# Reordering of the head section of a short-convolution block kernel (transposes, formed operands, plain products) and its use of PSUM banks

A Trainium2 kernel in Tile, reviewed for correctness before it was run.

## The reference

~~~python
import math
import jax, jax.numpy as jnp
from jax import lax
import numpy as np
D_MODEL = 1024
BATCH = 1
SEQ = 1024
DEPTH = 1
CHUNK = 64
N_MIXERS = 2
EXPAND = 2
D_INNER = EXPAND * D_MODEL
SC_WIDTH = 3
SSD_HEAD_DIM = 64
SSD_HEADS = D_INNER // SSD_HEAD_DIM
SSD_GROUPS = 8
SSD_HPG = SSD_HEADS // SSD_GROUPS
SSD_STATE = 128
SSD_CONV = 4
SSD_XBC = D_INNER + 2 * SSD_GROUPS * SSD_STATE
SSD_IN = D_INNER + SSD_XBC + SSD_HEADS
N_SC_LAYERS = (DEPTH + N_MIXERS - 1) // N_MIXERS
N_SSD_LAYERS = DEPTH // N_MIXERS
EPS = 1e-6
kernel_name = "hybrid_shortconv_ssd_sandwich"
def rms_norm(x, g):
    xf = x.astype(jnp.float32)
    y = xf * lax.rsqrt(jnp.mean(xf * xf, axis=-1, keepdims=True) + EPS)
    return (y * g.astype(jnp.float32)).astype(x.dtype)
def causal_dwconv(u, w):
    width, ch = w.shape
    return lax.conv_general_dilated(
        u, w[:, None, :].astype(u.dtype), window_strides=(1,),
        padding=[(width - 1, 0)], dimension_numbers=("NWC", "WIO", "NWC"),
        feature_group_count=ch)
def short_conv_mixer(u, w_in, conv_w, w_out):
    z, bg, cg, v = jnp.split(u @ w_in.astype(u.dtype), 4, axis=-1)
    y = bg * causal_dwconv(cg * v, conv_w) * jax.nn.silu(z)
    return y @ w_out.astype(u.dtype)
def ssd_chunked(x, dt, a, bm, cm):
    bsz, seqlen = x.shape[0], x.shape[1]
    nc = seqlen // CHUNK
    x = x.astype(jnp.float32).reshape(bsz, nc, CHUNK, SSD_GROUPS, SSD_HPG, SSD_HEAD_DIM)
    dt = dt.reshape(bsz, nc, CHUNK, SSD_GROUPS, SSD_HPG)
    a = a.reshape(SSD_GROUPS, SSD_HPG)
    bm = bm.astype(jnp.float32).reshape(bsz, nc, CHUNK, SSD_GROUPS, SSD_STATE)
    cm = cm.astype(jnp.float32).reshape(bsz, nc, CHUNK, SSD_GROUPS, SSD_STATE)
    a_cum = jnp.cumsum(dt * a, axis=2)
    xdt = x * dt[..., None]
    ac = jnp.moveaxis(a_cum, 2, -1)
    seg = ac[..., :, None] - ac[..., None, :]
    mask = jnp.tril(jnp.ones((CHUNK, CHUNK), dtype=bool))
    decay = jnp.exp(jnp.where(mask, seg, -jnp.inf))
    cb = jnp.einsum("bclgn,bcsgn->bcgls", cm, bm)
    y_diag = jnp.einsum("bcgkls,bcsgkp->bclgkp", cb[:, :, :, None] * decay, xdt)
    decay_states = jnp.exp(a_cum[:, :, -1:] - a_cum)
    states = jnp.einsum("bclgn,bclgk,bclgkp->bcgkpn", bm, decay_states, xdt)
    chunk_decay = jnp.exp(a_cum[:, :, -1])
    def step(h, inp):
        s, d = inp
        return h * d[..., None, None] + s, h
    h0 = jnp.zeros((bsz, SSD_GROUPS, SSD_HPG, SSD_HEAD_DIM, SSD_STATE), jnp.float32)
    _, h_prev = lax.scan(step, h0, (jnp.moveaxis(states, 1, 0), jnp.moveaxis(chunk_decay, 1, 0)))
    h_prev = jnp.moveaxis(h_prev, 0, 1)
    y_off = jnp.einsum("bclgn,bcgkpn,bclgk->bclgkp", cm, h_prev, jnp.exp(a_cum))
    return (y_diag + y_off).reshape(bsz, seqlen, SSD_HEADS, SSD_HEAD_DIM)
def ssd_mixer(u, w_in, conv_w, conv_b, dt_bias, a_log, d_skip, norm_w, w_out):
    bsz, seqlen, _ = u.shape
    proj = u @ w_in.astype(u.dtype)
    z = proj[..., :D_INNER]
    xbc = proj[..., D_INNER:D_INNER + SSD_XBC]
    dt_raw = proj[..., D_INNER + SSD_XBC:]
    xbc = jax.nn.silu(causal_dwconv(xbc, conv_w) + conv_b.astype(u.dtype))
    gn = SSD_GROUPS * SSD_STATE
    xs = xbc[..., :D_INNER]
    bm = xbc[..., D_INNER:D_INNER + gn]
    cm = xbc[..., D_INNER + gn:]
    dt = jax.nn.softplus(dt_raw.astype(jnp.float32) + dt_bias.astype(jnp.float32))
    a = -jnp.exp(a_log.astype(jnp.float32))
    y = ssd_chunked(xs, dt, a, bm, cm)
    y = y + d_skip.astype(jnp.float32)[:, None] * xs.astype(jnp.float32).reshape(
        bsz, seqlen, SSD_HEADS, SSD_HEAD_DIM)
    yg = (y.reshape(bsz, seqlen, D_INNER) * jax.nn.silu(z.astype(jnp.float32)))
    yg = yg.reshape(bsz, seqlen, SSD_GROUPS, D_INNER // SSD_GROUPS)
    yg = yg * lax.rsqrt(jnp.mean(yg * yg, axis=-1, keepdims=True) + EPS)
    yg = yg.reshape(bsz, seqlen, D_INNER) * norm_w.astype(jnp.float32)
    return yg.astype(u.dtype) @ w_out.astype(u.dtype)
def setup_inputs(seed: int = 0) -> dict:
    key = jax.random.key(seed)
    ks = jax.random.split(key, 16)
    f32 = jnp.float32
    x = jax.random.normal(ks[0], (BATCH, SEQ, D_MODEL), f32)
    pre_norm = 1.0 + 0.02 * jax.random.normal(ks[1], (DEPTH, D_MODEL), f32)
    post_norm = 1.0 + 0.02 * jax.random.normal(ks[2], (DEPTH, D_MODEL), f32)
    sc_w_in = jax.random.normal(ks[3], (N_SC_LAYERS, D_MODEL, 4 * D_INNER), f32) * D_MODEL ** -0.5
    sc_conv_w = jax.random.normal(ks[4], (N_SC_LAYERS, SC_WIDTH, D_INNER), f32) * SC_WIDTH ** -0.5
    sc_w_out = jax.random.normal(ks[5], (N_SC_LAYERS, D_INNER, D_MODEL), f32) * D_INNER ** -0.5
    ssd_w_in = jax.random.normal(ks[6], (N_SSD_LAYERS, D_MODEL, SSD_IN), f32) * D_MODEL ** -0.5
    ssd_conv_w = jax.random.normal(ks[7], (N_SSD_LAYERS, SSD_CONV, SSD_XBC), f32) * SSD_CONV ** -0.5
    ssd_conv_b = 0.01 * jax.random.normal(ks[8], (N_SSD_LAYERS, SSD_XBC), f32)
    dt0 = jnp.exp(jax.random.uniform(ks[9], (N_SSD_LAYERS, SSD_HEADS), f32,
                                     math.log(1e-3), math.log(1e-1)))
    ssd_dt_bias = dt0 + jnp.log(-jnp.expm1(-dt0))
    ssd_a_log = jnp.log(jax.random.uniform(ks[10], (N_SSD_LAYERS, SSD_HEADS), f32, 1.0, 16.0))
    ssd_d_skip = 1.0 + 0.1 * jax.random.normal(ks[11], (N_SSD_LAYERS, SSD_HEADS), f32)
    ssd_norm = 1.0 + 0.02 * jax.random.normal(ks[12], (N_SSD_LAYERS, D_INNER), f32)
    ssd_w_out = jax.random.normal(ks[13], (N_SSD_LAYERS, D_INNER, D_MODEL), f32) * D_INNER ** -0.5
    return {"x": x, "pre_norm": pre_norm, "post_norm": post_norm,
            "sc_w_in": sc_w_in, "sc_conv_w": sc_conv_w, "sc_w_out": sc_w_out,
            "ssd_w_in": ssd_w_in, "ssd_conv_w": ssd_conv_w, "ssd_conv_b": ssd_conv_b,
            "ssd_dt_bias": ssd_dt_bias, "ssd_a_log": ssd_a_log, "ssd_d_skip": ssd_d_skip,
            "ssd_norm": ssd_norm, "ssd_w_out": ssd_w_out}
def reference(x, pre_norm, post_norm, sc_w_in, sc_conv_w, sc_w_out, ssd_w_in, ssd_conv_w,
              ssd_conv_b, ssd_dt_bias, ssd_a_log, ssd_d_skip, ssd_norm, ssd_w_out):
    h = x
    for i in range(DEPTH):
        u = rms_norm(h, pre_norm[i])
        j = i // N_MIXERS
        if i % N_MIXERS == 0:
            m = short_conv_mixer(u, sc_w_in[j], sc_conv_w[j], sc_w_out[j])
        else:
            m = ssd_mixer(u, ssd_w_in[j], ssd_conv_w[j], ssd_conv_b[j], ssd_dt_bias[j],
                          ssd_a_log[j], ssd_d_skip[j], ssd_norm[j], ssd_w_out[j])
        h = h + rms_norm(m, post_norm[i])
    return h
_drawn_inputs = setup_inputs
def setup_inputs(seed=0):
    import zlib
    import numpy as np
    out = dict(_drawn_inputs(seed))
    spreads = {}
    factors = {}
    for name, (base, spread) in spreads.items():
        noise = np.random.default_rng([zlib.crc32(name.encode()), seed]).standard_normal(out[name].shape)
        drawn = base * np.exp(spread * noise) if base else spread * noise
        out[name] = __import__('jax').numpy.asarray(drawn.astype(out[name].dtype))
    for name, factor in factors.items():
        out[name] = (out[name] * factor).astype(out[name].dtype)
    return out
~~~

## The kernel before

This version deadlocked:

~~~text
DeadlockException: Deadlock detected!
Tile f_7_1_422 (needed by I-424, InstTensorScalarPtr from kernel.py::470) is waiting for a slot of tag 'bank' of pool 'psum' (bufs=8); all of that tag's slots are held by f_7_0_421, f_8_0_409, f_8_1_410, pk_0_1_363, pk_1_1_368, pk_4_1_353, pk_5_1_358, pp_2_0_373.
If the tiles on a line above must be live at the same time, raise bufs= for their tag or give some of them another tag.
  line 829, in kernel: with tile.TileContext(nc) as tc:
~~~

~~~python
from contextlib import ExitStack
import concourse.bass as bass
import concourse.tile as tile
from concourse import mybir
from concourse.masks import make_identity
from concourse._compat import with_exitstack
F32 = mybir.dt.float32
F32R = mybir.dt.float32r
BF16 = mybir.dt.bfloat16
AF = mybir.ActivationFunctionType
ALU = mybir.AluOpType
EPS = 1e-6
WARM = 14
@with_exitstack
def kernel_body(
    ctx: ExitStack,
    tc: tile.TileContext,
    x: bass.AP,
    pre_norm: bass.AP,
    post_norm: bass.AP,
    w_in: bass.AP,
    conv_w: bass.AP,
    w_out: bass.AP,
    out: bass.AP,
):
    nc = tc.nc
    P = 128
    _, L, D = x.shape
    CI = w_out.shape[1]
    NT = L // P
    NK = D // P
    NC = CI // P
    HB = 512
    NE = D // HB
    TAPS = conv_w.shape[1]
    KH = NK // 2
    KG = 4
    FC = 2 * P
    TH = NT // 2
    Z, BG, CG, V = 0, 1, 2, 3
    assert L == 2 * HB and D == 2 * HB and NK == NT == 8
    xf = x.rearrange("b l d -> (b l) d")
    of = out.rearrange("b l d -> (b l) d")
    wiv = w_in[0].rearrange("(k p) n -> p k n", p=P)
    wov = w_out[0].rearrange("(c p) n -> p c n", p=P)
    const = ctx.enter_context(tc.tile_pool(name="const", bufs=1))
    small = ctx.enter_context(tc.tile_pool(name="small", bufs=2))
    up = ctx.enter_context(tc.tile_pool(name="up", bufs=18))
    raw = ctx.enter_context(tc.tile_pool(name="raw", bufs=6))
    psum = ctx.enter_context(tc.tile_pool(name="psum", bufs=8, space=bass.MemoryType.PSUM))
    dram = ctx.enter_context(tc.tile_pool(name="dram", bufs=1, space=bass.MemoryType.DRAM))
    ctx.enter_context(tc.manual_schedule())
    def bank(name):
        return psum.tile([P, HB], F32, tag="bank", name=name)
    def flat(t):
        return t.rearrange("p a b -> p (a b)")
    eps_t = const.tile([P, 1], F32, tag="eps_t", name="eps_t")
    cw = const.tile([P, TAPS * NC], F32, tag="cw", name="cw")
    CH = NC // 2
    SK = {"c": 0, "e": 1, "f": 2, "d": 3}
    TK = {"d": 0, "e": 1, "g": 2, "c": 3}
    y_d = dram.tile([P, NC, L], F32, tag="y_d", name="y_d")
    s_d = dram.tile([P, 4, CH, HB], F32, tag="s_d", name="s_d")
    t_d = dram.tile([P, 4, CH, HB], F32, tag="t_d", name="t_d")
    def rstd_start(ss, name, n=1):
        sd = small.tile([P, n], F32, tag=f"sd{n}", name=f"sd_{name}")
        nc.scalar.activation(sd, ss, AF.Sqrt, bias=eps_t)
        return sd, ss, name, n
    def rstd_finish(started, more=EPS):
        sd, ss, name, n = started
        def col(tag):
            return small.tile([P, n], F32, tag=f"{tag}{n}", name=f"{tag}_{name}")
        ve, r0, nt, hr, rs = (col(tag) for tag in ("ve", "r0", "nt", "hr", "rs"))
        nc.vector.tensor_scalar(ve, ss, more, None, op0=ALU.add)
        nc.vector.reciprocal(r0, sd)
        nc.vector.tensor_scalar(hr, r0, -0.5, None, op0=ALU.mult)
        if n == 1:
            nc.vector.scalar_tensor_tensor(nt, r0, ve, r0, op0=ALU.mult, op1=ALU.mult)
        else:
            nc.vector.tensor_mul(nt, r0, r0)
            nc.vector.tensor_mul(nt, nt, ve)
        nc.vector.scalar_tensor_tensor(rs, nt, 3.0, hr, op0=ALU.subtract, op1=ALU.mult)
        return rs
    GROUPS = [(c, ty) for c in range(NC) for ty in (CG, V, Z, BG)]
    FIRST = GROUPS[:4]
    TRIPLES = [GROUPS[n : n + 3] for n in range(4, len(GROUPS), 3)]
    COLS = [(1, 2, 0) if t % 4 in (0, 3) else (2, 1, 0) if t % 4 == 1 else (2, 0, 1) for t in range(len(TRIPLES))]
    def new_u(name):
        return up.tile([P, 2, 2, HB], F32R, tag="u", name=name)
    def fetch_w(c, ty):
        t = raw.tile([P, KG, FC], F32, tag="raw", name=f"raw_{c}_{ty}")
        c0 = ty * CI + c * P
        nc.sync.dma_start(t.rearrange("p g (k n) -> p (g k) n", k=2), wiv[:, :, c0 : c0 + P])
        return t
    def split(src, hi, lo):
        nc.scalar.copy(hi, src)
        nc.vector.tensor_sub(lo, src, hi.bitcast(F32))
    def pass3(ps, hi, lo, u, kk, first, last):
        nc.tensor.matmul(ps, lo, u[:, 0, kk], start=first, stop=False, skip_group_check=True)
        nc.tensor.matmul(ps, hi, u[:, 1, kk], start=False, stop=False, skip_group_check=True)
        nc.tensor.matmul(ps, hi, u[:, 0, kk], start=False, stop=last, skip_group_check=True)
    CHAINS = {"X": (1, 5, 18, 11, 10, 12, 19), "Y": (9, 3, 17, 4, 15, 16), "V": (7, 8, 14), "Z": (6, 2), "W": (0, 13)}
    CHAIN = {i: (ch, j == 0) for ch, of_chain in CHAINS.items() for j, i in enumerate(of_chain)}
    ORDER = (7, 9, 1, 8, 3, 5, 14, 17, 18, 6, 4, 11, 0, 15, 16, 10, 2, 13, 12, 19)
    READS = {
        7: (((0, 0), -1), ((2, 0), -1)),
        9: (((0, 0), -1),),
        1: (((1, 1), 1),),
        3: (((1, 0), 1),),
        5: (((1, 0), 1),),
        14: (((1, 0), 1),),
        17: (((2, 0), -1),),
        18: (((0, 0), -1),),
        6: (((2, 1), 1),),
        4: (((2, 1), -1),),
        11: (((2, 0), -1),),
        16: (((1, 1), 1),),
        10: (((2, 1), -1),),
        2: (((2, 0), 1),),
        13: (((0, 0), 1),),
        19: (((0, 1), -1),),
    }
    LAST = {(1, 0): 14, (1, 1): 16, (2, 1): 10, (2, 0): 2, (0, 0): 13, (0, 1): 19}
    UNIT = {1: "21", 3: "30", 14: "10", 13: "10", 18: "00", 15: "11", 12: "11"}
    U = {}
    ws, es, wf, banks = {}, {}, {}, {}
    def fetch_triple(t):
        if t < len(TRIPLES):
            for j, g in zip(COLS[t], TRIPLES[t]):
                ws[t, j] = fetch_w(*g)
    def sums(t, steps):
        if t >= len(TRIPLES):
            return
        w0, w1, w2 = (ws[t, j] for j in range(3))
        if t not in es:
            es[t] = EP[t % 2].tile([P, 6, FC], F32, tag="e", name=f"e_{t}")
        e = es[t]
        add, sub = nc.gpsimd.tensor_add, nc.gpsimd.tensor_sub
        todo = {
            0: lambda: (add(w2[:, 0], w2[:, 0], w2[:, 1]), add(w2[:, 2], w2[:, 1], w2[:, 2])),
            1: lambda: sub(e[:, 0:2], w2[:, 0::2], w0[:, 0::2]),
            2: lambda: sub(e[:, 2], e[:, 1], w0[:, 3]),
            3: lambda: add(w1[:, 2], w2[:, 2], w1[:, 2]),
            4: lambda: sub(e[:, 3], w1[:, 2], w1[:, 0]),
            5: lambda: (sub(w0[:, 2], e[:, 3], w0[:, 2]), sub(w0[:, 0], e[:, 3], w0[:, 0])),
            6: lambda: sub(w0[:, 2], w0[:, 2], w0[:, 3]),
            7: lambda: sub(e[:, 4], w2[:, 1], w2[:, 3]),
            8: lambda: sub(e[:, 5], e[:, 4], w1[:, 3]),
            9: lambda: add(w2[:, 3], w1[:, 3], w2[:, 3]),
            10: lambda: sub(w1[:, 3], w1[:, 3], e[:, 2]),
            11: lambda: sub(w2[:, 3], e[:, 0], w2[:, 3]),
            12: lambda: sub(e[:, 3], e[:, 5], w1[:, 0]),
            13: lambda: add(w1[:, 0], w1[:, 0], w1[:, 1]),
            14: lambda: sub(e[:, 2], e[:, 0], w0[:, 3]),
            15: lambda: sub(w0[:, 3], w0[:, 3], w0[:, 1]),
        }
        for s in steps:
            todo[s]()
    UNITS = {
        "A": ((7, "w2", 2), (1, "w0", 2)),
        "B": ((9, "e", 2), (5, "e", 3)),
        "C": ((8, "w1", 2), (3, "w1", 3)),
        "D": ((14, "w1", 1), (18, "w0", 0)),
        "E": ((17, "e", 5), (6, "w2", 3)),
        "F": ((4, "e", 4), (15, "w1", 0)),
        "G": ((11, "e", 0), (0, "e", 1)),
        "H": ((16, "e", 3), (13, "w0", 1)),
        "I": ((10, "w2", 0), (2, "w2", 1)),
        "J": ((12, "w0", 3), (19, "e", 2)),
    }
    lows = []
    def run_lows():
        while lows:
            lows.pop(0)()
    def split_w(t, unit):
        if t >= len(TRIPLES):
            return
        at = {"w0": ws[t, 0], "w1": ws[t, 1], "w2": ws[t, 2], "e": es[t]}
        x = wp.tile([P, 2, 2 * FC], F32R, tag="w", name=f"w{unit}_{t}", bufs=5)
        ps = bank(f"w{unit}_{t}")
        (i, a, m), (j, b, n) = UNITS[unit]
        if a == b and n == m + 1:
            src = flat(at[a][:, m : n + 1])
            nc.scalar.copy(ps, src)
            nc.scalar.copy(x[:, 0], src)
        else:
            nc.scalar.copy(ps[:, :FC], at[a][:, m])
            nc.scalar.copy(ps[:, FC:], at[b][:, n])
            nc.scalar.copy(x[:, 0], ps)
        lows.append(lambda: nc.vector.tensor_sub(x[:, 1], ps, x[:, 0].bitcast(F32)))
        wf[t, i], wf[t, j] = (x, 0), (x, FC)
    def product(t, i):
        ch, first = CHAIN[i]
        if first:
            banks[t, ch] = bank(f"p{ch}_{t}")
        x, off = wf.pop((t, i))
        for kk in range(2):
            s = slice(off + kk * P, off + (kk + 1) * P)
            pass3(banks[t, ch], x[:, 0, s], x[:, 1, s], U[i], kk, first and kk == 0, kk == 1)
    acc, gts = {}, {}
    def tap(c, j):
        i = j * NC + c
        return cw[:, i : i + 1]
    def wide(pool, tag, name):
        return pool.tile([P, TAPS - 1 + HB], F32, tag=tag, name=name, bufs=5)
    def inner(t):
        return t[:, TAPS - 1 :]
    def target(c, ty, h):
        if ty == CG:
            t = gts[c, h] = wide(tmp, "gc", f"g_{c}_{h}")
            if h == 0:
                nc.gpsimd.memset(t[:, : TAPS - 1], 0.0)
        elif c == 1 and (ty, h) != (Z, 1):
            t = wide(tmp, "gc", f"gc_{c}_{ty}_{h}")
        else:
            t = wide(snp, "sn", f"sn_{c}_{ty}_{h}")
        return inner(t)
    now, have, waiting = [0], {}, []
    def run_due(at_once=False):
        moved = True
        while moved:
            moved = False
            for item in list(waiting):
                needs, gives, delay, do = item
                if all(n in have for n in needs):
                    if at_once or now[0] >= max(have[n] + delay.get(n[1], 0) for n in needs):
                        waiting.remove(item)
                        do()
                        have[gives] = now[0]
                        moved = True
    def when(needs, gives, delay, do):
        waiting.append((needs, gives, delay, do))
    def cv_of(c, h):
        return inner(gts[c, h])
    taps = {}
    def first_tap(c, h):
        taps[c, h] = bank(f"cv_{c}_{h}")
        nc.scalar.activation(taps[c, h], gts[c, h][:, :HB], AF.Copy, scale=tap(c, 0))
    def other_taps(c, h):
        ps = taps.pop((c, h))
        for j in range(1, TAPS):
            g = gts[c, h][:, j : j + HB]
            nc.vector.scalar_tensor_tensor(g if j == TAPS - 1 else ps, g, tap(c, j), ps, op0=ALU.mult, op1=ALU.add)
    def pad(c):
        nc.gpsimd.tensor_copy(gts[c, 1][:, : TAPS - 1], gts[c, 0][:, HB:])
    def gate_g(c, h, src, sign, direct):
        g = cv_of(c, h)
        if direct:
            nc.vector.scalar_tensor_tensor(g, src, float(sign), g, op0=ALU.mult, op1=ALU.mult)
        else:
            nc.gpsimd.tensor_mul(g, src, g)
        if h == 0:
            pad(c)
    def gate_y(c, h, src, sign, direct):
        cv = cv_of(c, h)
        if direct:
            nc.vector.scalar_tensor_tensor(cv, src, float(sign), cv, op0=ALU.mult, op1=ALU.mult)
        else:
            nc.vector.tensor_mul(cv, cv, src)
        y_half(c, h, cv)
    def use(c, ty, h, src, sign=1, direct=False):
        if ty == CG:
            assert not direct
            have[c, "cg", h] = now[0]
        elif ty == V:
            have[c, "v", h] = now[0]
            before = [(c, "cg", 0), (c, "cg", 1)] + ([(c, "g", 0)] if h else [])
            when([(c, "v", h)] + before, (c, "g", h), {}, lambda: gate_g(c, h, src, sign, direct))
            when([(c, "g", h)], (c, "t1", h), {"g": 2 if direct else 3}, lambda: first_tap(c, h))
            when([(c, "t1", h)], (c, "cv", h), {"t1": 2}, lambda: other_taps(c, h))
        elif ty == Z:
            t = target(c, ty, h) if direct else src
            nc.scalar.activation(t, src, AF.Silu, scale=float(sign))
            have[c, "silu", h] = now[0]
            when([(c, "cv", h), (c, "silu", h)], (c, "z", h), {"cv": 1, "silu": 1}, lambda: nc.gpsimd.tensor_mul(cv_of(c, h), cv_of(c, h), t))
        else:
            have[c, "bg", h] = now[0]
            when([(c, "z", h), (c, "bg", h)], (c, "y", h), {"z": 3}, lambda: gate_y(c, h, src, sign, direct))
    def read(t, i):
        ps = banks[t, CHAIN[i][0]]
        for (col, h), sign in READS.get(i, ()):
            c, ty = TRIPLES[t][COLS[t].index(col)]
            if (col, h) == (0, 1):
                use(c, ty, h, ps, sign, direct=True)
                continue
            if (t, col, h) not in acc:
                a = acc[t, col, h] = target(c, ty, h)
                if sign > 0:
                    nc.scalar.copy(a, ps)
                else:
                    nc.scalar.mul(a, ps, -1.0)
                continue
            a = acc[t, col, h]
            if sign > 0:
                nc.vector.tensor_add(a, ps, a)
            else:
                nc.vector.tensor_sub(a, a, ps)
            if LAST[col, h] == i:
                use(c, ty, h, acc.pop((t, col, h)))
    def more(dst, src):
        nc.gpsimd.dma_start(dst, src, accum_op=ALU.add)
    later = []
    def after(do):
        later.append((now[0] + 6, do))
    def run_later():
        if later and later[0][0] <= now[0]:
            later.pop(0)[1]()
    def y_half(c, h, cv):
        j = c % CH
        y = y_d[:, c, h * HB : (h + 1) * HB]
        s = {i: s_d[:, SK[i], j] for i in SK}
        if c < CH:
            if h == 0:
                nc.sync.dma_start(s["d"], cv)
                nc.sync.dma_start(s["c"], cv)
                nc.sync.dma_start(y, cv)
            else:
                nc.sync.dma_start(s["e"], cv)
                after(lambda: more(s["d"], s["e"]))
        else:
            if h == 0:
                nc.sync.dma_start(s["f"], cv)
            nc.sync.dma_start(y, cv)
            if h == 1:
                after(lambda: more(s["e"], y))
                after(lambda: more(s["c"], s["e"]))
                after(lambda: more(s["f"], s["c"]))
    def fetch_t(j):
        for i, k, e in (("e", 0, 0), ("d", 0, 1), ("c", 1, 1), ("g", 1, 0)):
            nc.sync.dma_start(t_d[:, TK[i], j], wov[:, k * CH + j, e * HB : (e + 1) * HB])
    def add_t(j, step):
        if step == 0:
            more(t_d[:, TK["e"], j], wov[:, j, HB:])
            more(t_d[:, TK["d"], j], wov[:, CH + j, HB:])
        elif step == 1:
            more(t_d[:, TK["c"], j], t_d[:, TK["e"], j])
        else:
            more(t_d[:, TK["g"], j], t_d[:, TK["c"], j])
    nc.gpsimd.memset(eps_t, EPS)
    mixed = ExitStack()
    snp = mixed.enter_context(tc.tile_pool(name="snp", bufs=1, reuse_waits="tile"))
    EP = {0: mixed.enter_context(tc.tile_pool(name="ep0", bufs=1, reuse_waits="tile"))}
    head = ExitStack()
    hp = head.enter_context(tc.tile_pool(name="head", bufs=1, reuse_waits="tile"))
    idle = hp.tile([P, P], F32, tag="idle", name="idle")
    nc.vector.memset(idle, 0.0)
    ident = hp.tile([P, P], F32, tag="ident", name="ident")
    make_identity(nc, ident)
    xa = hp.tile([P, TH, D], F32, tag="xa", name="xa")
    xb = hp.tile([P, TH, D], F32, tag="xb", name="xb")
    xs = [xa[:, t] for t in range(TH)] + [xb[:, t] for t in range(TH)]
    rows = hp.tile([P, 2 + TH, P], F32, tag="rows", name="rows")
    grow, cw_rows = rows[:NK, 0], rows[: TAPS * NC, 1]
    junk_v = new_u("junk_v")
    junk = up.tile([P, D], F32, tag="u", name="junk")
    sq = small.tile([P, NT], F32, tag="sq", name="sq", bufs=1)
    gcol = small.tile([P, NK], F32, tag="gcol", name="gcol", bufs=1)
    gneg = small.tile([P, NK], F32, tag="gneg", name="gneg", bufs=1)
    dg = rows[:, 2:]
    def load_x(t):
        nc.sync.dma_start(xs[t], xf[t * P : (t + 1) * P, :])
    nc.scalar.dma_start(grow, pre_norm.rearrange("a (k p) -> (a k) p", p=P))
    for t in range(TH):
        load_x(t)
    wg = {}
    warm = small.tile([P, 1], F32, tag="sd1", name="warm")
    nc.scalar.activation(warm, eps_t, AF.Sqrt)
    pw = bank("pw")
    def stir(n):
        for _ in range(n):
            nc.tensor.matmul(pw[:, :P], idle, idle, start=True, stop=True, skip_group_check=True)
    def square(t):
        nc.scalar.activation(junk, xs[t], AF.Square, scale=D ** -0.5, accum_out=sq[:, t : t + 1])
    def square_v(t):
        nc.vector.scalar_tensor_tensor(
            flat(junk_v[:, 0]), xs[t], 1.0 / D, xs[t], op0=ALU.mult, op1=ALU.mult, accum_out=sq[:, t : t + 1]
        )
    def pre_rstd(ts):
        return rstd_finish(rstd_start(sq[:, ts[0] : ts[-1] + 1], f"pre{ts[0]}", len(ts)))
    pk = {}
    def turn(k, t):
        if (k, t // TH) not in pk:
            pk[k, t // TH] = bank(f"pk_{k}_{t // TH}")
        dst = pk[k, t // TH][:, t % TH * P : (t % TH + 1) * P]
        src = xs[t][:, k * P : (k + 1) * P]
        if t < TH:
            nc.tensor.matmul(dst, src, dg[:, t], start=True, stop=True, skip_group_check=True)
        else:
            nc.tensor.transpose(dst, src, ident)
    B = {}
    def read_k(k, h):
        g, kk = k // 2, k % 2
        if kk == 0:
            B[g, h] = new_u(f"b{g}{h}")
        u, src, gc = B[g, h], pk[k, h], gcol[:, k : k + 1]
        nc.scalar.activation(u[:, 0, kk], src, AF.Copy, scale=gc)
        nc.vector.scalar_tensor_tensor(u[:, 1, kk], src, gc, u[:, 0, kk].bitcast(F32), op0=ALU.mult, op1=ALU.subtract)
    def by_tile(a):
        return a.rearrange("p (t l) -> p t l", t=TH)
    def col(h, k):
        return (xa, xb)[h][:, :, k * P : (k + 1) * P]
    def rebuild_a(k, h):
        nc.scalar.activation(col(h, k), by_tile(pk[k, h]), AF.Copy, scale=gcol[:, k : k + 1])
    def block(g, h):
        return (xa, xb)[h][:, :, 2 * g * P : 2 * (g + 1) * P].rearrange("p t (k l) -> p k t l", k=2)
    def as_block(u):
        return u.rearrange("p k (t l) -> p k t l", t=TH)
    plain_w, plain_ps, plain_k = {}, {}, {}
    def rebuild(eng, k, h):
        u = B[k // 2, h]
        eng.tensor_add(col(h, k), by_tile(u[:, 0, k % 2].bitcast(F32)), by_tile(u[:, 1, k % 2].bitcast(F32)))
    def high_w(n):
        plain_w[n] = up.tile([P, 2, D], F32R, tag="u", name=f"wn{n}")
        nc.scalar.copy(plain_w[n][:, 0], flat(wg[n]))
    def low_w(n):
        t = plain_w[n]
        nc.vector.tensor_sub(t[:, 1], flat(wg[n]), t[:, 0].bitcast(F32))
    def plain(n, h, ks):
        w = plain_w[n]
        for k in ks:
            first = (n, h) not in plain_ps
            if first:
                plain_ps[n, h] = bank(f"pp_{n}_{h}")
                plain_k[n, h] = 0
            plain_k[n, h] += 1
            hi, lo = (w[:, z, k * P : (k + 1) * P] for z in (0, 1))
            pass3(plain_ps[n, h], hi, lo, B[k // 2, h], k % 2, first, plain_k[n, h] == NK)
    def snap(n, h, gate=False):
        t = wide(snp, "sn", f"sp_{n}_{h}")
        if gate:
            gts[0, h] = t
        nc.scalar.activation(inner(t), plain_ps[n, h], AF.Silu if n == 2 else AF.Copy)
        return inner(t)
    def turn2(ks):
        for k in ks:
            for t in range(TH, NT):
                turn(k, t)
    STAGE = {}
    PLACE = {0: (0, 0), 17: (0, 1), 6: (1, 0), 4: (1, 1), 11: (2, 0), 16: (2, 1), 10: (3, 0), 19: (4, 0), 2: (4, 1)}
    def stage(i):
        n, j = PLACE[i]
        if n not in STAGE:
            STAGE[n] = up.tile([P, 2, 2, HB], F32, tag="u", name=f"s_{n}")
        return as_block(STAGE[n][:, j])
    FORM = {}
    def form(i, make):
        FORM[i] = [bank(f"f_{i}_{kk}") for kk in range(2)]
        for kk in range(2):
            make(by_tile(FORM[i][kk]), kk)
    def high_u(i):
        U[i] = u = new_u(f"u_{i}")
        for kk in range(2):
            if i in FORM:
                nc.scalar.copy(u[:, 0, kk], FORM[i][kk])
            else:
                nc.scalar.copy(as_block(u[:, 0])[:, kk], stage(i)[:, kk])
    def low_u(i):
        u = U[i]
        for kk in range(2):
            if i in FORM:
                nc.vector.tensor_sub(u[:, 1, kk], FORM[i][kk], u[:, 0, kk].bitcast(F32))
            else:
                nc.vector.tensor_sub(as_block(u[:, 1])[:, kk], stage(i)[:, kk], as_block(u[:, 0])[:, kk].bitcast(F32))
        FORM.pop(i, None)
    def make(eng, dst, kind, a, b):
        for kk in range(2):
            (eng.tensor_add if kind == "+" else eng.tensor_sub)(dst[:, kk], a[:, kk], b[:, kk])
    def turned(k, n, other, op):
        def do(dst, kk):
            nc.vector.scalar_tensor_tensor(dst, by_tile(pk[k + kk, 1]), n[:, k + kk : k + kk + 1], other[:, kk], op0=ALU.mult, op1=op)
        return do
    def half_of(a, h):
        return a.rearrange("p (j c) -> p j c", j=TAPS)[:, :, h * CH : (h + 1) * CH]
    b00, b10, b20, b30 = (block(g, 0) for g in range(4))
    b01, b11, b21, b31 = (block(g, 1) for g in range(4))
    stir(WARM)
    for t in range(TH):
        square(t)
        if t == 0:
            wg[0], wg[1] = fetch_w(*FIRST[0]), fetch_w(*FIRST[1])
            for t2 in range(TH, NT):
                load_x(t2)
            wg[2], wg[3] = fetch_w(*FIRST[2]), fetch_w(*FIRST[3])
            nc.sync.dma_start(cw_rows, conv_w[0].rearrange("t (c p) -> (t c) p", p=P))
            ws[0, 2], ws[0, 0] = fetch_w(*TRIPLES[0][1]), fetch_w(*TRIPLES[0][2])
        rs = pre_rstd([t])
        nc.vector.tensor_scalar(dg[:, t], ident, rs, None, op0=ALU.mult)
        for k in range(NK - 1 if t < 2 else KH):
            turn(k, t)
        if t == 0:
            pg = pw[:, P : P + NK]
            nc.tensor.transpose(pg, grow, ident[:NK, :NK])
        if t == 1:
            nc.vector.tensor_copy(gcol, pg)
            nc.vector.tensor_scalar(gneg, pg, -1.0, None, op0=ALU.mult)
            stir(2)
    high_w(0)
    low_w(0)
    for k in range(KH):
        read_k(k, 0)
    high_w(1)
    low_w(1)
    ws[0, 1] = fetch_w(*TRIPLES[0][0])
    for k in range(KH):
        plain(0, 0, [k])
        for t in (2, 3) if k < KH - 1 else range(TH):
            turn(k + KH, t)
    read_k(4, 0)
    square(TH)
    square_v(TH + 1)
    plain(1, 0, range(KH))
    for k in (5, 6, 7):
        read_k(k, 0)
    square_v(TH + 3)
    square(TH + 2)
    high_w(2)
    low_w(2)
    plain(0, 0, range(KH, NK))
    plain(1, 0, range(KH, NK))
    rs2 = pre_rstd(list(range(TH, NT)))
    for j in range(TH):
        x2 = xs[TH + j]
        if j % 2:
            nc.vector.tensor_scalar(x2, x2, rs2[:, j : j + 1], None, op0=ALU.mult)
        else:
            nc.scalar.activation(x2, x2, AF.Copy, scale=rs2[:, j : j + 1])
    hold = small.tile([P, 1], F32, tag="hold", name="hold", bufs=1)
    nc.gpsimd.tensor_copy(hold, xs[NT - 1][:, :1])
    sn0 = {}
    snap(0, 0, True)
    nc.gpsimd.memset(gts[0, 0][:, : TAPS - 1], 0.0)
    sn0[1] = snap(1, 0)
    turn2((4, 5, 0, 1))
    plain(2, 0, range(NK))
    high_w(3)
    for k in (4, 5, 0, 1):
        rebuild(nc.vector, k, 0)
    for k in (6, 7, 2, 3):
        rebuild(nc.gpsimd, k, 0)
    low_w(3)
    form(8, lambda dst, kk: nc.vector.tensor_add(dst, b00[:, kk], b20[:, kk]))
    read_k(4, 1)
    read_k(5, 1)
    high_u(8)
    form(7, turned(4, gcol, b20, ALU.subtract))
    low_u(8)
    read_k(0, 1)
    read_k(1, 1)
    high_u(7)
    form(9, turned(4, gneg, b30, ALU.add))
    low_u(7)
    for k in (4, 5, 0, 1):
        rebuild_a(k, 1)
    high_u(9)
    form(5, turned(4, gneg, b00, ALU.subtract))
    low_u(9)
    plain(3, 0, range(KH))
    sn0[2] = snap(2, 0)
    turn2((6, 7))
    high_u(5)
    for k in (6, 7):
        read_k(k, 1)
    plain(3, 0, range(KH, NK))
    low_u(5)
    for k in (6, 7):
        rebuild_a(k, 1)
    pc = bank("pcw")
    nc.tensor.transpose(pc[:, : TAPS * NC], cw_rows, ident[: TAPS * NC, : TAPS * NC])
    turn2((2, 3))
    sn0[3] = snap(3, 0)
    for k in (2, 3):
        read_k(k, 1)
    nc.scalar.copy(half_of(cw, 0), half_of(pc[:, : TAPS * NC], 0))
    nc.scalar.mul(half_of(cw, 1), half_of(pc[:, : TAPS * NC], 1), -1.0)
    sums(0, range(12))
    make(nc.gpsimd, stage(0), "-", b30, b20)
    make(nc.gpsimd, b10, "+", b10, stage(0))
    form("q", turned(2, gcol, b21, ALU.subtract))
    q = [by_tile(a) for a in FORM.pop("q")]
    late = (4, 5, 0, 1, 6, 7, 2, 3)
    for n in range(4):
        plain(n, 1, late)
    for kk in range(2):
        nc.vector.tensor_add(stage(19)[:, kk], q[kk], b31[:, kk])
    for kk in range(2):
        nc.vector.tensor_sub(stage(16)[:, kk], q[kk], b01[:, kk])
    make(nc.vector, stage(6), "-", b01, stage(19))
    make(nc.vector, stage(17), "+", stage(6), b30)
    make(nc.vector, stage(11), "-", stage(6), b00)
    make(nc.gpsimd, stage(4), "-", b31, b30)
    make(nc.vector, stage(2), "+", stage(11), b10)
    make(nc.vector, stage(10), "-", b00, b01)
    head.close()
    EP[1] = mixed.enter_context(tc.tile_pool(name="ep1", bufs=1, reuse_waits="tile"))
    wp = mixed.enter_context(tc.tile_pool(name="wp", bufs=1, reuse_waits="tile"))
    tmp = mixed.enter_context(tc.tile_pool(name="tmp", bufs=1, reuse_waits="tile"))
    nc.gpsimd.tensor_mul(inner(gts[0, 0]), inner(gts[0, 0]), sn0[1])
    snap(0, 1, True)
    pad(0)
    for unit in "ABCD":
        split_w(0, unit)
        run_lows()
    gate_g(0, 1, plain_ps[1, 1], 1, True)
    high_u(0)
    first_tap(0, 0)
    low_u(0)
    first_tap(0, 1)
    other_taps(0, 0)
    other_taps(0, 1)
    sums(0, range(12, 16))
    silu1 = snap(2, 1)
    for i, (g, h) in ((1, (2, 1)), (3, (3, 0)), (14, (1, 0)), (13, (1, 0)), (18, (0, 0)), (15, (1, 1)), (12, (1, 1))):
        U[i] = B[g, h]
    LATE = [17, 6, 4, 11, 16, 10, 2, 19]
    def first_chunk(s):
        if s == 3:
            for h, t in ((0, sn0[2]), (1, silu1)):
                nc.gpsimd.tensor_mul(cv_of(0, h), cv_of(0, h), t)
        elif s == 9:
            gate_y(0, 0, sn0[3], 1, False)
        elif s == 10:
            gate_y(0, 1, plain_ps[3, 1], 1, True)
    OUT = [(i, h) for i in "abcedfg" for h in (0, 1)]
    UNITS_O = [(side, i, h) for i, h in OUT for side in "uy"]
    CQ = CH // 2
    fetched, OP = [], {}
    def fetch_unit():
        n = len(fetched)
        if n >= len(UNITS_O):
            return
        side, i, h = UNITS_O[n]
        js = slice(h * CQ, (h + 1) * CQ)
        far = slice(CH + h * CQ, CH + (h + 1) * CQ)
        if side == "u":
            plain_u = {"a": wov[:, js, :HB], "b": wov[:, far, :HB], "f": wov[:, far, HB:]}
            src = plain_u[i] if i in plain_u else t_d[:, TK[i], js]
            r = []
            for q in (0, 1):
                r.append(raw.tile([P, 2, HB], F32, tag="raw", name=f"r{side}_{i}{h}{q}"))
                nc.sync.dma_start(r[q], src[:, 2 * q : 2 * q + 2])
        else:
            plain_y = {"a": y_d[:, js, :HB], "b": y_d[:, far, :HB], "g": y_d[:, far, HB:]}
            src = plain_y[i] if i in plain_y else s_d[:, SK[i], js]
            t = up.tile([P, 2, 2, HB], F32, tag="u", name=f"r{side}_{i}{h}")
            nc.sync.dma_start(t.rearrange("p a b c -> p (a b) c"), src)
            r = [t[:, 0], t[:, 1]]
        fetched.append(r)
    def split_unit():
        n = len(OP)
        if n >= 2 * len(UNITS_O):
            return
        side, i, h = UNITS_O[n // 2]
        q = n % 2
        t = new_u(f"o{side}_{i}{h}{q}")
        src, hi, lo = flat(fetched[n // 2][q]), flat(t[:, 0]), flat(t[:, 1])
        if (side, i) == ("u", "c"):
            nc.scalar.mul(hi, src, -1.0)
            nc.vector.scalar_tensor_tensor(lo, src, -1.0, hi.bitcast(F32), op0=ALU.mult, op1=ALU.subtract)
        else:
            split(src, hi, lo)
        OP[side, i, h, q] = t
    END = len(TRIPLES) - 1
    SUMS = {1: (0,), 2: (1,), 3: (2,), 4: (3,), 5: (4,), 6: (5,), 7: (6,), 8: (7,), 9: (8,), 10: (9,), 11: (10,), 12: (11,), 17: (12, 13), 18: (14,), 19: (15,)}
    SPLIT = {2: "E", 6: "F", 8: "G", 9: "H", 11: "I", 13: "J"}
    SPLIT_0 = {1: "G", 4: "H", 6: "E", 8: "F", 11: "I", 13: "J"}
    NEXT = {15: "A", 16: "B", 18: "C", 20: "D"}
    ORDER_0 = (7, 9, 1, 8, 3, 5, 14, 18, 0, 13, 17, 6, 4, 11, 15, 16, 10, 2, 12, 19)
    fetch_triple(1)
    for t in range(len(TRIPLES)):
        for s, i in enumerate(ORDER if t else ORDER_0, 1):
            now[0] += 1
            product(t, i)
            read(t, i)
            run_lows()
            if t == 0:
                first_chunk(s)
                if s % 2 and LATE:
                    n = LATE.pop(0)
                    high_u(n)
                    lows.append(lambda n=n: low_u(n))
            run_due()
            for unit in (SPLIT if t else SPLIT_0).get(s, ""):
                split_w(t, unit)
            for unit in NEXT.get(s, ""):
                split_w(t + 1, unit)
            sums(t + 1, SUMS.get(s, ()))
            if s == 14:
                fetch_triple(t + 2)
            if s in (7, 14, 20):
                run_later()
            if 2 <= t < 2 + 2 * CH:
                j = (t - 2) // 2
                if t % 2 == 0 and s == 3:
                    fetch_t(j)
                if t % 2 == 0 and s == 15:
                    add_t(j, 0)
                if t % 2 == 1 and s in (15, 20):
                    add_t(j, 1 + (s == 20))
            if t == END - 1 and s == 14 or t == END and s in (2, 3, 5, 15, 17, 19):
                fetch_unit()
            if t == END and s >= 4 and len(OP) < 2 * len(fetched) - 2:
                split_unit()
    run_due(True)
    while later:
        later.pop(0)[1]()
    mixed.close()
    p2 = ctx.enter_context(tc.tile_pool(name="p2", bufs=1, reuse_waits="tile"))
    gpost = p2.tile([P, D], F32, tag="gpost", name="gpost")
    nc.sync.dma_start(gpost, post_norm.broadcast_to([P, D]))
    xr = p2.tile([P, 2, D], F32, tag="xr", name="xr")
    gx = p2.tile([P, TH, HB], F32, tag="gx", name="gx")
    res = p2.tile([P, 3, TH, HB], F32, tag="res", name="res")
    jk = p2.tile([P, HB], BF16, tag="jk", name="jk")
    so = small.tile([P, NT, NE], F32, tag="so", name="so", bufs=1)
    C11, C12, C22 = (res[:, j] for j in range(3))
    ob = {}
    def out_mm(i, h, q):
        which = i if i == "b" else "v" if i in "ef" else "x"
        if (which, q) not in ob:
            ob[which, q] = bank(f"po_{which}{q}")
        ps = ob[which, q]
        for k in range(CQ):
            u, y = OP["u", i, h, k // 2], OP["y", i, h, k // 2]
            hi, lo = (y[:, z, k % 2, q * P : (q + 1) * P] for z in (0, 1))
            first, last = i in "abe" and h == 0 and k == 0, h == 1 and k == CQ - 1
            nc.tensor.matmul(ps, lo, u[:, 0, k % 2], start=first, stop=False, skip_group_check=True)
            nc.tensor.matmul(ps, hi, u[:, 1, k % 2], start=False, stop=False, skip_group_check=True)
            nc.tensor.matmul(ps, hi, u[:, 0, k % 2], start=False, stop=last, skip_group_check=True)
    def halves_of(t):
        q = t % TH
        return (C11[:, q], C12[:, q]) if t < TH else (ob["x", q], C22[:, q])
    def norm_square(t, e):
        nc.scalar.activation(jk, halves_of(t)[e], AF.Square, scale=D ** -0.5, accum_out=so[:, t, e : e + 1])
    def load_res(t):
        nc.sync.dma_start(xr[:, t % 2], xf[t * P : (t + 1) * P, :])
    def store(t, e, src):
        nc.sync.dma_start(of[t * P : (t + 1) * P, e * HB : (e + 1) * HB], src)
    sums_of = {}
    def early_half(t):
        e = 0 if t < TH else 1
        norm_square(t, e)
        o = halves_of(t)[e]
        nc.vector.tensor_mul(o, o, gpost[:, e * HB : (e + 1) * HB])
        sums_of[t] = small.tile([P, 1], F32, tag="ss", name=f"ss_{t}", bufs=NT)
        nc.vector.tensor_scalar(sums_of[t], so[:, t, e : e + 1], EPS, None, op0=ALU.add)
    def finish_o(t):
        early = 0 if t < TH else 1
        late = 1 - early
        o, r = halves_of(t), xr[:, t % 2].rearrange("p (e d) -> p e d", e=NE)
        gl = gpost[:, late * HB : (late + 1) * HB]
        ss, sl = sums_of[t], so[:, t, late : late + 1]
        sd = small.tile([P, 1], F32, tag="sd1", name=f"sd_post{t}")
        nc.scalar.activation(sd, sl, AF.Sqrt, bias=ss)
        if t < TH:
            rs = rstd_finish((sd, sl, f"post{t}", 1), ss)
            z = o[late]
            nc.vector.scalar_tensor_tensor(z, z, rs, gl, op0=ALU.mult, op1=ALU.mult)
            nc.gpsimd.tensor_sub(z, r[:, late], z)
        else:
            z = gx[:, t - TH]
            nc.vector.scalar_tensor_tensor(z, o[late], -1.0, gl, op0=ALU.mult, op1=ALU.mult)
            rs = rstd_finish((sd, sl, f"post{t}", 1), ss)
            nc.vector.scalar_tensor_tensor(z, z, rs, r[:, late], op0=ALU.mult, op1=ALU.add)
            store(t, late, z)
        nc.vector.scalar_tensor_tensor(o[early], o[early], rs, r[:, early], op0=ALU.mult, op1=ALU.add)
        store(t, early, o[early])
        if t < TH:
            store(t, late, z)
    def combine(i, q):
        x_, v_ = ob["x", q], ob.get(("v", q))
        if i == "a":
            nc.scalar.copy(C11[:, q], x_)
        elif i == "b":
            nc.vector.tensor_sub(C11[:, q], C11[:, q], ob["b", q])
            early_half(q)
        elif i == "c":
            nc.scalar.copy(C12[:, q], x_)
        elif i == "e":
            nc.scalar.copy(C22[:, q], v_)
        elif i == "d":
            nc.vector.tensor_add(C22[:, q], x_, C22[:, q])
            early_half(q + TH)
        elif i == "f":
            nc.vector.tensor_add(C12[:, q], v_, C12[:, q])
            norm_square(q, 1)
        else:
            norm_square(q + TH, 0)
    def finish_row(t):
        finish_o(t)
        if t + 2 < NT:
            load_res(t + 2)
    for n, (i, h) in enumerate(OUT[:-2]):
        if (i, h) == ("f", 0):
            load_res(0)
            load_res(1)
        for q in range(TH):
            out_mm(i, h, q)
        for z in range(4):
            split_unit()
            if z % 2:
                fetch_unit()
        if h == 1:
            for q in range(TH):
                combine(i, q)
                if i == "f" and q > 0:
                    finish_row(q - 1)
    finish_row(TH - 1)
    assert len(OP) == 2 * len(UNITS_O)
    for q in range(TH):
        for h in (0, 1):
            out_mm("g", h, q)
        combine("g", q)
        finish_row(q + TH)
_INS = ["x", "pre_norm", "post_norm", "sc_w_in", "sc_conv_w", "sc_w_out"]
def kernel(**inputs):
    import numpy as np
    import concourse.bacc as bacc
    from concourse.bass_utils import run_bass_kernel_spmd
    nc = bacc.Bacc("TRN2", target_bir_lowering=False, num_devices=1, dynamic_dma_scratch_size=2048)
    arrays, args = {}, []
    for name in _INS:
        a = np.ascontiguousarray(inputs[name])
        arrays[f"in_{name}"] = a
        args.append(
            nc.dram_tensor(f"in_{name}", a.shape, mybir.dt.from_np(a.dtype), kind="ExternalInput").ap()
        )
    shape = arrays["in_x"].shape
    args.append(nc.dram_tensor("out_0", shape, F32, kind="ExternalOutput").ap())
    with tile.TileContext(nc) as tc:
        kernel_body(tc, *args)
    r = run_bass_kernel_spmd(nc, [arrays], core_ids=[0])
    return r.results[0]["out_0"]
~~~

## The change

The change lowers the number of PSUM banks alive while the first operands are formed, because the earlier version ran out of the eight slots of tag `bank`. Second-half transposes are produced in smaller groups. The conv-weight transpose is moved up to where banks are free, and `form` can now write its result over transposed banks that are no longer needed. Part of `plain(0, 1, ...)` is moved forward to keep TensorE busy between groups, and the main loop is left as it was.

~~~diff
--- before.py
+++ after.py
@@ -442,10 +442,10 @@
         if n not in STAGE:
             STAGE[n] = up.tile([P, 2, 2, HB], F32, tag="u", name=f"s_{n}")
         return as_block(STAGE[n][:, j])
     FORM = {}
-    def form(i, make):
-        FORM[i] = [bank(f"f_{i}_{kk}") for kk in range(2)]
+    def form(i, make, at=None):
+        FORM[i] = at or [bank(f"f_{i}_{kk}") for kk in range(2)]
         for kk in range(2):
             make(by_tile(FORM[i][kk]), kk)
     def high_u(i):
         U[i] = u = new_u(f"u_{i}")
@@ -529,58 +529,62 @@
     sn0 = {}
     snap(0, 0, True)
     nc.gpsimd.memset(gts[0, 0][:, : TAPS - 1], 0.0)
     sn0[1] = snap(1, 0)
-    turn2((4, 5, 0, 1))
+    turn2((4, 5))
+    pc = bank("pcw")
+    nc.tensor.transpose(pc[:, : TAPS * NC], cw_rows, ident[: TAPS * NC, : TAPS * NC])
     plain(2, 0, range(NK))
     high_w(3)
     for k in (4, 5, 0, 1):
         rebuild(nc.vector, k, 0)
     for k in (6, 7, 2, 3):
         rebuild(nc.gpsimd, k, 0)
     low_w(3)
+    nc.scalar.copy(half_of(cw, 0), half_of(pc[:, : TAPS * NC], 0))
+    nc.scalar.mul(half_of(cw, 1), half_of(pc[:, : TAPS * NC], 1), -1.0)
     form(8, lambda dst, kk: nc.vector.tensor_add(dst, b00[:, kk], b20[:, kk]))
-    read_k(4, 1)
-    read_k(5, 1)
+    for k in (4, 5):
+        read_k(k, 1)
     high_u(8)
     form(7, turned(4, gcol, b20, ALU.subtract))
     low_u(8)
-    read_k(0, 1)
-    read_k(1, 1)
     high_u(7)
     form(9, turned(4, gneg, b30, ALU.add))
     low_u(7)
-    for k in (4, 5, 0, 1):
+    for k in (4, 5):
         rebuild_a(k, 1)
     high_u(9)
-    form(5, turned(4, gneg, b00, ALU.subtract))
+    form(5, turned(4, gneg, b00, ALU.subtract), [pk[4, 1], pk[5, 1]])
     low_u(9)
     plain(3, 0, range(KH))
     sn0[2] = snap(2, 0)
-    turn2((6, 7))
+    turn2((0, 1))
     high_u(5)
-    for k in (6, 7):
+    for k in (0, 1):
         read_k(k, 1)
     plain(3, 0, range(KH, NK))
     low_u(5)
+    turn2((6, 7))
+    for k in (0, 1):
+        rebuild_a(k, 1)
+    for k in (6, 7):
+        read_k(k, 1)
+    plain(0, 1, (4, 5, 0, 1))
+    turn2((2, 3))
+    sn0[3] = snap(3, 0)
     for k in (6, 7):
         rebuild_a(k, 1)
-    pc = bank("pcw")
-    nc.tensor.transpose(pc[:, : TAPS * NC], cw_rows, ident[: TAPS * NC, : TAPS * NC])
-    turn2((2, 3))
-    sn0[3] = snap(3, 0)
     for k in (2, 3):
         read_k(k, 1)
-    nc.scalar.copy(half_of(cw, 0), half_of(pc[:, : TAPS * NC], 0))
-    nc.scalar.mul(half_of(cw, 1), half_of(pc[:, : TAPS * NC], 1), -1.0)
     sums(0, range(12))
     make(nc.gpsimd, stage(0), "-", b30, b20)
     make(nc.gpsimd, b10, "+", b10, stage(0))
     form("q", turned(2, gcol, b21, ALU.subtract))
     q = [by_tile(a) for a in FORM.pop("q")]
-    late = (4, 5, 0, 1, 6, 7, 2, 3)
-    for n in range(4):
-        plain(n, 1, late)
+    plain(0, 1, (6, 7, 2, 3))
+    for n in range(1, 4):
+        plain(n, 1, (4, 5, 0, 1, 6, 7, 2, 3))
     for kk in range(2):
         nc.vector.tensor_add(stage(19)[:, kk], q[kk], b31[:, kk])
     for kk in range(2):
         nc.vector.tensor_sub(stage(16)[:, kk], q[kk], b01[:, kk])
~~~

## The check

The check is the build for the chip, then a run in the instruction-level simulator with its race detector on. The run must end, and the outputs must be finite and agree with the reference within bounds. The ways it can end:

A. it passes
B. a data race: two accesses to the same memory (SBUF, PSUM or DRAM) that nothing orders, a PSUM bank conflict among them
C. a semaphore race: a wait that different increments can meet, or an increment or clear that is not ordered with a wait and can change what the wait sees
D. deadlock or hang: instructions wait on each other for ever, whether the build finds the cycle, the simulator stops, or the run times out
E. NaN or inf turns up in an output or on the way
F. wrong values: finite, but they differ from the reference by more than the check allows
G. a read of memory that was never written or still holds another tile's data, or an access out of bounds
H. the build refuses the kernel: no space, an operand or instruction that the hardware rules do not allow, or a check of the builder such as low-precision accumulation
I. the chip stops the program with an error

## The review, before the run

**PSUM banks in the head (tag `bank`, 8 slots), in code order.**
- The first loop holds `pw` and `pk_0_0..pk_6_0`, which is 8. `pw` ends at `stir(2)` and `read_k` for k = 0 to 3 frees `pk_0_0..pk_3_0`, so `pk_7_0` fits later.
- After `snap(1, 0)` no bank is live. `turn2((4, 5))`, `pcw` and `pp_2_0` make 4, and the `cw` copies free `pcw`, leaving 3.
- `form(8)` gives 5 and `form(7)` gives 7. `low_u(8)` returns to 5, `form(9)` gives 7, and `low_u(7)` and `low_u(9)` bring it to 3.
- `form(5, ..., [pk[4, 1], pk[5, 1]])` takes no new bank.
- Later peaks are 5 at `turn2((0, 1))` and `turn2((6, 7))`, 6 at `turn2((2, 3))`, and 6 with the `q` pair beside the four `pp_*_1`.

The reported deadlock at `f_7_1` is gone.

**In-place form(5).** Input and output are the same addresses element for element. `read_k` and `rebuild_a` for k = 4, 5 and forms 7 and 9 all come earlier in code. Only `high_u(5)` and `low_u(5)` read afterwards. Safe.

**Reordered data.**
- `plain(0, 1, (4, 5, 0, 1))` needs `B[2, 1]` and `B[0, 1]`, and both are written by then.
- `plain_k` reaches 8 in the second call, so start and stop are right. The open group has its own bank, so no other `start` clears its written bits (the Trainium skill, "PSUM — Partial Sum Buffer").
- `rebuild_a` for k = 0, 1, 6, 7 overwrites `xb` columns only after their transposes. The stages read them later.
- No VectorE instruction here takes two PSUM tensors.

**Other pools.**
- `raw` (6): `ws[0, 1]` follows `low_w(0)`, and `fetch_triple(1)` makes exactly 6. `fetch_triple(t + 2)` comes after unit J at s = 13.
- `wp` (5): the peak is 5 under both `SPLIT` and `SPLIT_0`.
- `snp` (5): `sp_0_0, sp_2_0, sp_3_0, sp_0_1, sp_2_1` are the five.
- SBUF is about 227.0 thousand bytes of 227.3 thousand after the 2048-byte scratch. It is tight but fits.

**The `up` pool (tag `u`, `bufs=18`) deserves the least trust.** Every product reads `U[i]` for every triple, so each operand tile stays live until the last triple.
- `high_u` makes 13 tiles: 8, 7, 9, 5, 0, then `LATE = [17, 6, 4, 11, 16, 10, 2, 19]`.
- The other seven products alias five tiles: `B[2, 1]`, `B[3, 0]`, `B[1, 0]`, `B[0, 0]`, `B[1, 1]`.
- That is 18 permanent tiles in 18 slots.

The late operands are made from `STAGE` tiles, and those also come from `up` with `tag="u"`. Counting from the end of the head:
- 5 B tiles, u_7, u_8, u_9, u_5 and s_0..s_4 make 14. `high_u(0)` makes 15.
- s = 1: u_17 makes 16; s_0 goes, 15.
- s = 3, 5: u_6 and u_4 make 17; s_1 goes, 16.
- s = 7, 9: u_11 and u_16 make 18; s_2 goes, 17.
- s = 11: u_10 makes 18; s_3 goes, 17.
- s = 13: u_2 makes 18. s_4 stays, because `PLACE` puts 19 at (4, 0) beside 2 at (4, 1).
- s = 15: u_19 would be the 19th.

The first write of u_19 is `nc.scalar.copy(as_block(u[:, 0])[:, kk], stage(i)[:, kk])`, which itself reads s_4. `low_u(19)` reads s_4 again later. The other 17 slots hold operands needed through the final triple. No release can come before this copy, and it waits for a slot. Changing the order of `LATE` cannot help: the last staged operand always needs its source beside all 18 operands.

The earlier report named only the PSUM wait because VectorE stopped long before this point. The lines involved are untouched by the change.

**Races, numerics, uninitialised reads.** Tile orders all accesses through tiles, and `gts` pads are set by `memset` or `pad`. The algebra of the formed operands is the same as before. None of this is reached if scheduling stops.

Chances: A 5%, B 1%, C 0.5%, D 89%, E 0.5%, F 2%, G 0.5%, H 1%, I 0.5%.

Forecast: D.

## The result

The version deadlocked.

~~~text
DeadlockException: Deadlock detected!
Tile u_19_941 (needed by I-942, InstTensorCopy from kernel.py::456) is waiting for a slot of tag 'u' of pool 'up' (bufs=18); all of that tag's slots are held by b00_236, b10_241, b11_530, b21_407, b30_295, s_4_646, u_0_703, u_10_883, u_11_828, u_16_859, u_17_739, u_2_911, u_4_800, u_5_464, u_6_772, u_7_421, u_8_412, u_9_432.
Tile raw_3_3_1177 (needed by I-1178, InstDMACopy from kernel.py::93) is waiting for a slot of tag 'raw' of pool 'raw' (bufs=6); all of that tag's slots are held by raw_1_1_722, raw_2_0_929, raw_2_1_931, raw_2_2_724, raw_2_3_726, raw_3_2_933.
If the tiles on a line above must be live at the same time, raise bufs= for their tag or give some of them another tag.
  line 833, in kernel: with tile.TileContext(nc) as tc:
~~~

## The repair

A later version passed the same check. Against the failing version:

~~~diff
--- before.py
+++ after.py
@@ -126,7 +126,7 @@
     ws, es, wf, banks = {}, {}, {}, {}
     def fetch_triple(t):
         if t < len(TRIPLES):
-            for j, g in zip(COLS[t], TRIPLES[t]):
+            for j, g in sorted(zip(COLS[t], TRIPLES[t]), key=lambda a: (2, 0, 1).index(a[0])):
                 ws[t, j] = fetch_w(*g)
     def sums(t, steps):
         if t >= len(TRIPLES):
@@ -210,7 +210,7 @@
             t = gts[c, h] = wide(tmp, "gc", f"g_{c}_{h}")
             if h == 0:
                 nc.gpsimd.memset(t[:, : TAPS - 1], 0.0)
-        elif c == 1 and (ty, h) != (Z, 1):
+        elif c == 1 and (ty == V or (ty, h) == (Z, 0)):
             t = wide(tmp, "gc", f"gc_{c}_{ty}_{h}")
         else:
             t = wide(snp, "sn", f"sn_{c}_{ty}_{h}")
@@ -436,8 +436,12 @@
             for t in range(TH, NT):
                 turn(k, t)
     STAGE = {}
-    PLACE = {0: (0, 0), 17: (0, 1), 6: (1, 0), 4: (1, 1), 11: (2, 0), 16: (2, 1), 10: (3, 0), 19: (4, 0), 2: (4, 1)}
+    PLACE = {0: (0, 0), 17: (0, 1), 6: (1, 0), 4: (1, 1), 11: (2, 0), 16: (2, 1), 10: (3, 0), 2: (3, 1)}
     def stage(i):
+        if i == 19:
+            if i not in STAGE:
+                STAGE[i] = raw.tile([P, 2, HB], F32, tag="raw", name="s_19")
+            return as_block(STAGE[i])
         n, j = PLACE[i]
         if n not in STAGE:
             STAGE[n] = up.tile([P, 2, 2, HB], F32, tag="u", name=f"s_{n}")
@@ -666,7 +670,7 @@
     END = len(TRIPLES) - 1
     SUMS = {1: (0,), 2: (1,), 3: (2,), 4: (3,), 5: (4,), 6: (5,), 7: (6,), 8: (7,), 9: (8,), 10: (9,), 11: (10,), 12: (11,), 17: (12, 13), 18: (14,), 19: (15,)}
     SPLIT = {2: "E", 6: "F", 8: "G", 9: "H", 11: "I", 13: "J"}
-    SPLIT_0 = {1: "G", 4: "H", 6: "E", 8: "F", 11: "I", 13: "J"}
+    SPLIT_0 = {1: "F", 4: "G", 7: "H", 8: "E", 11: "I", 13: "J"}
     NEXT = {15: "A", 16: "B", 18: "C", 20: "D"}
     ORDER_0 = (7, 9, 1, 8, 3, 5, 14, 18, 0, 13, 17, 6, 4, 11, 15, 16, 10, 2, 12, 19)
     fetch_triple(1)
~~~

## Which parts matter

Each of these was run through the same check:

- the repair without its part at lines 129 to 129 (from `for j, g in zip(COLS[t], TRIPLES[t]):`) of the failing version: passed the check
- the repair without its part at lines 669 to 669 (from `SPLIT_0 = {1: "G", 4: "H", 6: "E", 8: "F", 11: "I", 13: "J"}`) of the failing version: passed the check
- only the part of the repair at lines 439 to 441 (from `PLACE = {0: (0, 0), 17: (0, 1), 6: (1, 0), 4: (1, 1), 11: (2, 0), 16: `) of the failing version: deadlocked ("DeadlockException: Deadlock detected! / Tile raw_3_0_1179 (needed by I-1180, InstDMACopy from kernel.py::93) is waiting for a slot of tag 'raw' of pool 'raw' (bufs=6); all of that tag's slots are held by raw_1_1_722, raw_2_0_929, raw_2_1_931, raw_2_3_726, raw_3_2_933, raw_3_3_1177. / Tile gc_1_1_1_1133 (needed by I-1134, InstTensorCopy from kernel.py::289) is waiting for a slot of tag 'gc' of pool 'tmp' (bufs=5); all of that tag's slots are held by g_1_0_796, g_1_1_768, g_2_0_1073, g_2_1_1050, gc_1_1_0_1019.")
- the repair without its part at lines 213 to 213 (from `elif c == 1 and (ty, h) != (Z, 1):`) of the failing version: deadlocked ("DeadlockException: Deadlock detected! / Tile raw_3_1_1179 (needed by I-1180, InstDMACopy from kernel.py::93) is waiting for a slot of tag 'raw' of pool 'raw' (bufs=6); all of that tag's slots are held by raw_1_1_722, raw_2_0_929, raw_2_1_931, raw_2_3_724, raw_3_0_1177, raw_3_2_933. / Tile gc_1_1_1_1133 (needed by I-1134, InstTensorCopy from kernel.py::289) is waiting for a slot of tag 'gc' of pool 'tmp' (bufs=5); all of that tag's slots are held by g_1_0_796, g_1_1_769, g_2_0_1073, g_2_1_1050, gc_1_1_0_1019.")
- only the part of the repair at lines 129 to 129 (from `for j, g in zip(COLS[t], TRIPLES[t]):`) of the failing version: deadlocked, as before
- only the part of the repair at lines 213 to 213 (from `elif c == 1 and (ty, h) != (Z, 1):`) of the failing version: deadlocked, as before

## Why

**The `up` fault.** Tag `u` has 18 slots (`bufs=18`). `product(t, i)` reads `U[i]` for every triple, so each operand tile stays live until the last of the 20 triples.

- `high_u` makes 13 of these tiles: u_8, u_7, u_9, u_5, u_0, then the eight of `LATE`.
- The other seven products alias five B tiles: b21, b30, b10, b00, b11.
- Together that is 18 permanent tiles, so no slot is left over.

The late operands are copied out of `STAGE` tiles, which come from the same tag: `STAGE[n] = up.tile([P, 2, 2, HB], F32, tag="u", name=f"s_{n}")`. `PLACE` puts 19 at `(4, 0)`, and 19 is last in `LATE`.

In code order the waiter comes first. `high_u(19)` runs in triple 0 at s = 15 and is the first write of u_19. It reads s_4 itself. The last reader of s_4, `low_u(19)`, is queued there and runs through `run_lows()` at s = 16. The other 17 holders are read again through the last triple. The tool's list agrees: five `b` tiles, twelve `u_` tiles and s_4. Its `kernel.py::456` is the `nc.scalar.copy` from `stage(i)`.

**The `raw` line is a consequence.** The splits of triple 1 start with unit A at s = 15, behind the stalled ScalarE copy. raw_1_1, raw_2_2 and raw_2_3 therefore stay held, and triple 2 fills the other three slots. raw_3_3, the first fetch of triple 3, finds no slot.

**A second fault lay behind it.** Tag `gc` has 5 slots, and the old `elif c == 1 and (ty, h) != (Z, 1):` put both BG halves of c = 1 there.

- BG of c = 1 falls in triple 1 as column 2. By s = 5 that triple has written gc_1_1_0, g_2_1 and g_2_0, while g_1_0 and g_1_1 are still live: five tiles.
- At s = 10 product 6 first writes gc_1_1_1, the sixth.
- `gate_y` for c = 1 needs the BG sums, which finish at s = 16 and s = 17. The g_2 tiles are needed until c = 2 has its own BG, in triple 2.

So every holder's last reader comes after the waiter.

**What the repair does.** The `PLACE`/`stage` lines move s_19 to a `raw` slot and put 2 beside 10 in s_3. When u_19 is written, 17 operands remain and it takes slot 18; s_3 is freed by `low_u(2)` at s = 14. The runs show that this part is not enough alone: it clears the `u` wait and then stops at gc_1_1_1. The `target` line alone leaves the first deadlock in place. The repair without the `target` line stops at gc_1_1_1 as well. The `target` part is therefore needed. The repair without the `PLACE` part was not run, but no other part changes the count of tag `u`, so that part is needed by the count. Each of the two lowers the demand on the tag that ran out.

**Not needed one at a time.** The repair passes without the sorted fetch order, and passes without the new `SPLIT_0`. With s_19 in `raw`, triple 0, s_19 and triple 1 ask for seven of six slots. Both lines bear on that: they free the old w1 earlier and fetch the new w1 last. The run with only the `PLACE` part had neither line and still reached triple 1.

**Not settled.** `PLACE`/`stage` plus the `target` line, with both other parts left out together, was not run. It is the smallest repair the evidence suggests. Raising `bufs=` was not run either.

The edits under review concern PSUM and did not cause this. The earlier version's `bank` deadlock no longer appears, and the `STAGE` lines were already in the earlier version.

## On a chip

The build stops at the end of `with tile.TileContext(nc) as tc:`, so no program reaches a chip. The slot demand is real rather than a quirk of the checker: the same waits, if emitted, could never be met, and the Trainium skill's "Debugging Trainium Hangs" names unsatisfiable waits as a cause of hangs.

## The review in hindsight

The review was right, and the step that decided it was the running count of tag `u`: 18 permanent operands in 18 slots, then "s = 15: u_19 would be the 19th", with s_4 still held because `PLACE` puts 19 at `(4, 0)`. The tool's list of holders is the same set.

It has one real gap. Under "Other pools" it counted `raw`, `wp` and `snp` but never tag `gc` of `tmp`. The old condition in `target` sends both BG halves of c = 1 there. Adding g_1_0, g_1_1, g_2_0, g_2_1 and gc_1_1_0 would have shown that gc_1_1_1 is a sixth tile for five slots. The forecast did not depend on it, but a repair that mended only tag `u` would, by that count, have deadlocked again, as the run with only the `PLACE` part did. The review's words "The reported deadlock at f_7_1 is gone" fit the new message, which names no `bank` tile.

## What to carry to other kernels

When a change removes a slot deadlock, count every tag of every pool through the whole kernel, because the report shows only the waits that are reached. Here the `bank` wait came before the `u` wait, and the `u` wait before the `gc` wait. For operands that stay live to the end and together fill every slot of their tag, check that the source tile of the last one to be made does not come from the same tag: its first write needs the new slot while the source is still held. A second waiting line in the report may only be a consequence, so find which engine stopped first before repairing it.
